# A change to a kernel

A Trainium2 kernel in Tile for eight cores. Each change is traced through the code before it is run; then its result is given, and at the end why.

## The inputs

From the reference program:

~~~python
D_MODEL = 4096
BATCH = 1
SEQ = 256
DEPTH = 1
CTX_LEN = 256
GRID_W = 64
MIX_WIDTH = D_MODEL
RET_WIDTH = MIX_WIDTH // 2
CONV_WIDTH = MIX_WIDTH - RET_WIDTH
RET_HEADS = 8
RET_HEAD_DIM = RET_WIDTH // RET_HEADS
RET_CHUNK = 128
CONV_KERNEL = 31
ROPE_BASE = 10000.0
NORM_EPS = 1e-6
IN_COLS = 4 * RET_WIDTH + 3 * CONV_WIDTH
kernel_name = "hymba_retention_conformer_dit_block"
_drawn_inputs = setup_float32
def setup_float32(seed: int = 0) -> dict:
    key = jax.random.key(0)
    ks = jax.random.split(key, 18)
    f32 = jnp.float32
    nrm = lambda k, s: jax.random.normal(k, s, f32)
    base_decay = jnp.log1p(-(2.0 ** (-5.0 - jnp.arange(RET_HEADS, dtype=f32))))
    return {
        "x": nrm(ks[0], (BATCH, SEQ, D_MODEL)),
        "c": nrm(ks[1], (BATCH, D_MODEL)),
        "ctx": nrm(ks[2], (BATCH, CTX_LEN, D_MODEL)),
        "c_ctx": nrm(ks[3], (D_MODEL,)),
        "ada_w": nrm(ks[4], (DEPTH, D_MODEL, 3 * D_MODEL)) * (0.5 * D_MODEL ** -0.5),
        "ada_b": 0.01 * nrm(ks[5], (DEPTH, 3 * D_MODEL)),
        "pre_norm_g": 1.0 + 0.05 * nrm(ks[6], (DEPTH, D_MODEL)),
        "post_norm_g": 1.0 + 0.05 * nrm(ks[7], (DEPTH, D_MODEL)),
        "w_in": nrm(ks[8], (DEPTH, D_MODEL, IN_COLS)) * (D_MODEL ** -0.5),
        "ret_log_decay_fwd": base_decay[None, :] * (1.0 + 0.1 * nrm(ks[9], (DEPTH, RET_HEADS))),
        "ret_log_decay_bwd": base_decay[None, :] * (1.0 + 0.1 * nrm(ks[10], (DEPTH, RET_HEADS))),
        "ret_gn_g": 1.0 + 0.05 * nrm(ks[11], (DEPTH, RET_WIDTH)),
        "conv_dw_w": nrm(ks[12], (DEPTH, CONV_KERNEL, CONV_WIDTH)) * (CONV_KERNEL ** -0.5),
        "conv_dw_b": 0.01 * nrm(ks[13], (DEPTH, CONV_WIDTH)),
        "conv_ln_g": 1.0 + 0.05 * nrm(ks[14], (DEPTH, CONV_WIDTH)),
        "conv_ln_b": 0.01 * nrm(ks[15], (DEPTH, CONV_WIDTH)),
        "w_out": nrm(ks[16], (DEPTH, MIX_WIDTH, D_MODEL)) * (MIX_WIDTH ** -0.5),
    }
def setup_float32(seed=0):
    import zlib
    import numpy as np
    out = dict(_drawn_inputs(seed))
    spreads = {}
    factors = {'ada_b': 4.012,
     'post_norm_g': 3.779,
     'ret_gn_g': 4.552,
     'conv_dw_b': 8.0,
     'conv_ln_g': 6.079,
     'conv_ln_b': 61.407}
    for name, (base, spread) in spreads.items():
        noise = np.random.default_rng([zlib.crc32(name.encode()), seed]).standard_normal(out[name].shape)
        drawn = base * np.exp(spread * noise) if base else spread * noise
        out[name] = __import__('jax').numpy.asarray(drawn.astype(out[name].dtype))
    for name, factor in factors.items():
        out[name] = (out[name] * factor).astype(out[name].dtype)
    return out
def setup_inputs():
    return {k: jnp.asarray(v).astype(jnp.bfloat16) for k, v in setup_float32(0).items()}
~~~

## The kernel

This version passes the check below.

~~~python
import math
import ml_dtypes
import numpy as np
from concourse import bass, mybir
from concourse.libnrt import PhysicalAddress, get_dma_mask_from_physical, logical_to_physical_core_id
F32 = mybir.dt.float32
BF16 = mybir.dt.bfloat16
Alu = mybir.AluOpType
Act = mybir.ActivationFunctionType
EPS = 1e-6
GROUPS = [list(range(8))]
S8 = ("core_a", "core_b", "hbm")
C_PERM, C_COS, C_SIN = 0, 128, 640
C_N = 1152
C0_ID, C0_SELV, C0_SEL4 = 0, 128, 130
C0_N = 134
def input_shard_spec():
    return {
        "ret_log_decay_fwd": (None, S8),
        "ret_log_decay_bwd": (None, S8),
        "ret_gn_g": (None, S8),
        "conv_dw_w": (None, None, S8),
        "conv_dw_b": (None, S8),
        "conv_ln_g": (None, S8),
        "conv_ln_b": (None, S8),
        "c": (None, S8),
        "c_ctx": (S8,),
        "ada_w": (None, S8, None),
        "w_out": (None, None, S8),
        "post_norm_g": (None, S8),
    }
def _const_tables():
    z = np.zeros((128, C0_N), np.float32)
    z[:, C0_ID:C0_ID + 128] = np.eye(128)
    z[0:32, C0_SELV] = 1.0
    z[32:64, C0_SELV + 1] = 1.0
    for R in range(8):
        for g in range(2):
            z[2 * R + g, C0_SEL4 + g] = 1.0
    t = np.zeros((128, C_N), np.float32)
    for c in range(128):
        t[(c + 64) % 128, C_PERM + c] = 1.0
    tok = np.arange(256, dtype=np.float32)
    pos = [np.floor(tok / 64), tok % 64]
    inv = (10000.0 ** (-np.arange(64, dtype=np.float32) / 64)).astype(np.float32)
    for h in range(2):
        ang = inv[:, None] * pos[h][None, :]
        cs, sn = np.cos(ang), np.sin(ang)
        t[:, C_COS + 256 * h:C_COS + 256 * (h + 1)] = np.concatenate([cs, cs], 0)
        t[:, C_SIN + 256 * h:C_SIN + 256 * (h + 1)] = np.concatenate([-sn, sn], 0)
    return z.astype(ml_dtypes.bfloat16), t.astype(ml_dtypes.bfloat16)
def kernel(tc, ins, outs):
    from contextlib import ExitStack
    with ExitStack() as es:
        _body(tc, ins, outs, es)
def _body(tc, ins, outs, es):
    nc = tc.nc
    ve, ac, pe, gp, sy = nc.vector, nc.scalar, nc.tensor, nc.gpsimd, nc.sync
    out = outs[0]
    x = ins["x"][0].rearrange("(t p) (c r n) -> t p c r n", p=128, c=4, r=8)
    ctx = ins["ctx"][0].rearrange("(t p) (c r n) -> t p c r n", p=128, c=4, r=8)
    ada_w = ins["ada_w"][0].rearrange("(kt p) n -> p kt n", p=128)
    ada_b = ins["ada_b"][0]
    w_in = ins["w_in"][0].rearrange("(kt p) n -> p kt n", p=128)
    w_out = ins["w_out"][0].rearrange("(kt p) n -> p kt n", p=128)
    crow = ins["c"][0].rearrange("(r f) -> r f", f=128)
    ccrow = ins["c_ctx"].rearrange("(r f) -> r f", f=128)
    c0t, c1t = _const_tables()
    c0_d = nc.inline_tensor(c0t, name="consts_a")
    c1_d = nc.inline_tensor(c1t, name="consts_b")
    P = lambda name, bufs=1: es.enter_context(tc.tile_pool(name=name, bufs=bufs))
    pp = P("persist")
    blkp = P("blkp", 19)
    hp = P("hp", 4)
    ep = P("ep", 2)
    tmp = P("tmp", 2)
    latep = P("latep", 4)
    psA = es.enter_context(tc.psum_pool(name="psA", bufs=5))
    psB = es.enter_context(tc.psum_pool(name="psB", bufs=3))
    def T(shape, dt, name):
        return pp.tile(shape, dt, name=name)
    def L(shape, dt, name):
        return latep.tile(shape, dt, name=name, tag="l2k")
    def psb(shape, dt, name):
        return psB.tile(shape, dt, name=name, tag="psB")
    cst0 = T([128, C0_N], BF16, "cst0")
    ac.dma_start(cst0[:], c0_d[:, :])
    v2 = T([8, 128], BF16, "v2")
    vb = T([12, 128], BF16, "vb")
    ac.dma_start(v2[0:4, :], crow)
    ac.dma_start(v2[4:8, :], ccrow)
    DEPTH = 4
    issued, gates = [], []
    def after(ld, ins):
        tc.add_manual_dep(ld.ins, ins.ins.name,
                          mybir.DependencyInfo(mybir.DependencyClass.Sync, mybir.DependencyReason.DATA))
    def bulk(ld):
        if len(issued) >= DEPTH:
            after(ld, issued[-DEPTH])
        for g in gates:
            after(ld, g)
        gates.clear()
        issued.append(ld)
    def blk(view, eng=sy):
        t = blkp.tile([128, 2048], BF16, name="blk", tag="blk")
        a = view.shape[1]
        v = t[:].rearrange("p (a b) -> p a b", a=a)
        for i in range(2):
            s = slice(i * a // 2, (i + 1) * a // 2)
            bulk(eng.dma_start(v[:, s], view[:, s]))
        return v
    def load_ada(c, t, h, eng=sy):
        base = 4096 * t + 1024 * c + 512 * h
        return blk(ada_w[:, :, base:base + 512], eng)
    def load_w(j, kb):
        W[j, kb] = blk(w_in[:, 8 * kb:8 * kb + 8, bass.ds(pid[0] * 256 + 2048 * j, 256)])
    W, ada, pid = {}, {}, []
    xs = T([128, 4, 512], BF16, "xs")
    def load_x(src, g0):
        for t in range(2):
            ld = sy.dma_start(xs[:, g0 + t, :].rearrange("p (c r n) -> p c r n", c=4, r=1), src[t][:, :, bass.ds(pid[0], 1), :])
            if g0 and gates:
                after(ld, gates[0])
    ada[0] = {}
    for h in range(2):
        ada[0][0, h] = load_ada(0, 0, h)
        if h == 0:
            pid.append(sy.partition_id())
            load_x(x, 0)
    brow = ada_b.rearrange("(t c r f) -> t c r f", t=3, c=4, r=8)
    for t in range(2):
        sy.dma_start(vb[4 * t:4 + 4 * t, :].rearrange("c (r f) -> c r f", r=1), brow[t][:, bass.ds(pid[0], 1), :])
    sy.dma_start(vb[8:12, :].rearrange("c (r f) -> c r f", r=1),
                 ins["pre_norm_g"][0].rearrange("(c r f) -> c r f", c=4, r=8)[:, bass.ds(pid[0], 1), :])
    for h in range(2):
        ada[0][1, h] = load_ada(0, 1, h)
    ORD0 = (4, 1, 2, 5, 6, 3, 0)
    ORD = (1, 2, 4, 5, 6, 3, 0)
    load_w(4, 0)
    load_w(1, 0)
    cst = T([128, C_N], BF16, "cst")
    v3 = T([35, 256], BF16, "v3")
    lgr = T([1, 2], BF16, "lgr")
    gbp = T([1, 1024], BF16, "gbp")
    xo = T([128, 2, 512], BF16, "xo")
    ident = cst0[:, C0_ID:C0_ID + 128]
    selv = cst0[:, C0_SELV:C0_SELV + 2]
    perm = cst[:, C_PERM:C_PERM + 128]
    cosT = cst[:, C_COS:C_COS + 512]
    sinT = cst[:, C_SIN:C_SIN + 512]
    H = [hp.tile([128, 8, 512], BF16, name="H", tag="h") for _ in range(4)]
    G = [T([64, 256], BF16, f"G{c}") for c in range(4)]
    sG2 = [T([16, 128], F32, f"sG2{v}") for v in range(2)]
    cc_cm = tc.collective(replica_groups=GROUPS, sems=14,
                          shared_outs=[g[:] for g in sG2] + [g[:] for g in G] + [h[:] for h in H])
    cc = cc_cm.__enter__()
    s_h = [cc.sems[0:2], cc.sems[11:13], cc.sems[2:4], (cc.sems[4], cc.sems[13])]
    s_ss = cc.sems[5:7]
    s_a = cc.sems[7:11]
    ms = tc.manual_schedule(engines={mybir.EngineType.PE})
    ms.__enter__()
    ms2 = tc.manual_schedule(engines={mybir.EngineType.DVE, mybir.EngineType.Activation})
    ms2.__enter__()
    pv = psb([128, 8], BF16, "pv")
    pe.transpose(pv[:], v2[:], ident[0:8, 0:8])
    csM = T([128, 4, 32], BF16, "csM")
    ve.memset(csM[:], 0.0)
    ac.activation(csM[:, :, 0:2], pv[:].rearrange("p (v k) -> p k v", v=2), Act.Silu)
    bT = T([128, 12], F32, "bT")
    def bias_t():
        pvb = psb([128, 12], BF16, "pvb")
        pe.transpose(pvb[:], vb[:], ident[0:12, 0:12])
        ve.tensor_copy(bT[:], pvb[:])
        ve.tensor_scalar_add(bT[:, 4:8], bT[:, 4:8], 1.0)
    cf = T([128, C0_N], F32, "cf")
    ve.tensor_copy(cf[:], cst0[:])
    identf = cf[:, C0_ID:C0_ID + 128]
    mhalf = T([128, 2], F32, "mhalf")
    ve.memset(mhalf[:], -0.5)
    epst = T([128, 1], F32, "epst")
    ve.memset(epst[:], EPS)
    ones = T([128, 128], BF16, "ones")
    ve.memset(ones[:], 1.0)
    onesf = T([128, 128], F32, "onesf")
    ve.memset(onesf[:], 1.0)
    def stats(v):
        ss = tmp.tile([128, 2], F32, name="ss", tag="ss")
        for g in range(2):
            junk = tmp.tile([128, 512], BF16, name="junk", tag="qb")
            ac.activation(junk[:], xs[:, 2 * v + g, :], Act.Square, accum_out=ss[:, g:g + 1])
        pst2 = psb([2, 128], F32, "pst2")
        pe.matmul(pst2[:], lhsT=ss[:], rhs=identf, start=True, stop=True)
        sr2 = tmp.tile([2, 128], F32, name="sr2", tag="sr2")
        ac.copy(sr2[:], pst2[:])
        inc = cc.remote_dma_broadcast_einops(sG2[v][:], sr2[:], remote_sem=s_ss[v], repeat="R p f -> S (R p) f")
        cc.wait_inc(s_ss[v], inc, acquire=[sG2[v][:]])
    stats(0)
    warm = T([128, 1], F32, "warm")
    ac.activation(warm[:], epst[:], Act.Sqrt)
    last_e = [None]
    def ada_mm(c):
        E = ep.tile([128, 8, 2, 128], BF16, name="E", tag="E")
        for t, h in ((0, 0), (0, 1), (1, 0), (1, 1)):
            ps = psb([128, 4, 128], F32, "psada")
            for k in range(4):
                pe.matmul(ps[32 * k:32 * k + 32, :, :], lhsT=csM[:, k, :], rhs=ada[c][t, h][:, k, :],
                          start=True, stop=True, tile_position=(0, 32 * k))
            ve.tensor_copy(E[:, 4 * h:4 * h + 2, t, :], ps[:, 0:2, :])
            last_e[0] = ac.copy(E[:, 4 * h + 2:4 * h + 4, t, :], ps[:, 2:4, :])
        inc = 0
        Ev = E[:].rearrange("p s t q -> p s (t q)")
        for v in range(2):
            inc += cc.remote_dma_broadcast_einops(G[c][32 * v:32 * v + 32, :], Ev[v::32], remote_sem=s_a[c],
                                                  rearrange="R j S f -> S (R j) f")
        cc.wait_inc(s_a[c], inc, acquire=[G[c][:]])
    xT = T([128, 4, 512], BF16, "xT")
    def x_norm(v):
        p4 = psb([128, 2], F32, "p4")
        pe.matmul(p4[:], lhsT=sG2[v][:], rhs=cf[0:16, C0_SEL4:C0_SEL4 + 2], start=True, stop=True)
        rs4 = tmp.tile([128, 2], F32, name="rs4", tag="rs4")
        ac.activation(rs4[:], p4[:], Act.Sqrt, bias=epst[:], scale=1.0 / 4096)
        ve.reciprocal(rs4[:], rs4[:])
        for g in range(2):
            ve.tensor_scalar_mul(xs[:, 2 * v + g, :], xs[:, 2 * v + g, :], rs4[:, g:g + 1])
    def x_transpose(v):
        ps = psb([128, 4, 256], BF16, "pstr")
        for c in range(4):
            for g in range(2):
                pe.transpose(ps[:, c, 128 * g:128 * g + 128], xs[:, 2 * v + g, 128 * c:128 * c + 128], ident)
        ve.tensor_copy(xT[:, 0, 256 * v:256 * v + 256], ps[:, 0, :])
        ac.copy(xT[:, 1:4, 256 * v:256 * v + 256], ps[:, 1:4, :])
    def fold(c):
        ps = psb([128, 2, 2], F32, "psfold")
        for t in range(2):
            pe.matmul(ps[:, t, :], lhsT=G[c][:, 128 * t:128 * t + 128], rhs=selv[0:64, :], start=True, stop=True)
        AS = T([128, 2, 2], F32, f"AS{c}")
        ve.tensor_scalar(AS[:, 1, :], ps[:, 1, :], bT[:, 4 + c:5 + c], bT[:, 8 + c:9 + c], Alu.add, Alu.mult)
        ve.tensor_scalar_add(AS[:, 0, :], ps[:, 0, :], bT[:, c:c + 1])
        hl = tmp.tile([128, 512], BF16, name="hl", tag="hl")
        def mod(v):
            s = slice(256 * v, 256 * v + 256)
            return ve.tensor_scalar(hl[:, s], xT[:, c, s], AS[:, 1, v:v + 1], AS[:, 0, v:v + 1], Alu.mult, Alu.add)
        def send(v):
            sm = s_h[c][v]
            s = slice(256 * v, 256 * v + 256)
            inc = cc.remote_dma_broadcast_einops(H[c][:, :, s], hl[:, s], remote_sem=sm, repeat="R p f -> S p R f")
            cc.wait_inc(sm, inc, acquire=[H[c][:, :, s]])
        if c:
            mod(0)
            send(0)
            mod(1)
            send(1)
        return mod, send
    acc = {g: T([128, 512], F32, f"acc{g}") for g in (0, 1, 2, 3, 4, 5, 6, "kc", "vc")}
    def proj(g, kb):
        j = {"kc": 1, "vc": 2}.get(g, g)
        c0 = 256 if g in ("kc", "vc") else 0
        ps = psA.tile([128, 512], F32, name="psp", tag="psA")
        wt, ht = W[j, kb], H[kb]
        for h in range(2):
            o = ps[:, 256 * h:256 * h + 256]
            for k in range(8):
                if j == 2:
                    pe.matmul(o, lhsT=ht[:, k, c0 + 128 * h:c0 + 128 * h + 128], rhs=wt[:, k, :], start=k == 0, stop=k == 7)
                else:
                    pe.matmul(o, lhsT=wt[:, k, 128 * h:128 * h + 128], rhs=ht[:, k, c0:c0 + 256], start=k == 0, stop=k == 7)
        return ps
    GORD0 = (4, 1, 2, 5, "kc", "vc", 6, 3, 0)
    GORD = (1, 2, "kc", "vc", 4, 5, 6, 3, 0)
    ada_mm(0)
    bias_t()
    gates.append(last_e[0])
    load_x(ctx, 2)
    x_norm(0)
    x_transpose(0)
    mod, send = fold(0)
    gates.append(mod(0))
    for j in ORD0[2:4]:
        load_w(j, 0)
    send(0)
    def tables_a():
        pv3 = psb([128, 2, 36], BF16, "pv3")
        for b in range(2):
            pe.transpose(pv3[:, b, 0:35], v3[:, 128 * b:128 * (b + 1)], ident[0:35, 0:35])
        ve.tensor_copy(v3T[:], pv3[:, :, 0:35])
        ve.tensor_scalar_mul(wch[:], v3T[:, :, 0:31], 0.5)
        plg = psb([128, 2], F32, "plg")
        pe.matmul(plg[:], lhsT=ones[0:1, :], rhs=lgr[:], start=True, stop=True)
        ve.tensor_copy(lgf[:], plg[:])
    v3T = T([128, 2, 35], F32, "v3T")
    wch = T([128, 2, 31], BF16, "wch")
    lgf = T([128, 2], F32, "lgf")
    mask = T([128, 4, 256], F32, "mask")
    ln16 = T([128, 1], F32, "ln16")
    bfb = T([128, 2], F32, "bfb")
    nlgb = T([128, 1], F32, "nlgb")
    D = T([128, 256], F32, "D")
    ve.memset(ln16[:], -math.log(16.0))
    gp.iota(D[:], [[1, 256]], base=0, channel_multiplier=-1, allow_small_or_imprecise_dtypes=True)
    def tables_mask(jt):
        if jt == 0:
            ve.tensor_scalar(bfb[:], lgf[:], 256.0, -math.log(16.0), Alu.mult, Alu.add)
            ve.tensor_scalar_mul(nlgb[:], lgf[:, 1:2], -1.0)
        tt_ = lambda n: tmp.tile([128, 256], F32, name=n, tag="t1k")
        d, p1 = tt_("d"), tt_("p1")
        ve.tensor_scalar_add(d[:], D[:], -128.0 * jt)
        ve.tensor_scalar_max(p1[:], d[:], 0.0)
        ac.activation(mask[:, jt], p1[:], Act.Exp, bias=ln16[:], scale=lgf[:, 0:1])
        p2, e2 = tt_("p2"), tt_("e2")
        ve.tensor_scalar(p2[:], d[:], -1.0, 0.0, Alu.mult, Alu.max)
        ac.activation(e2[:], p2[:], Act.Exp, bias=ln16[:], scale=lgf[:, 1:2])
        ve.tensor_tensor(mask[:, jt], mask[:, jt], e2[:], Alu.add)
        ne, dd = tt_("ne"), tt_("dd")
        ve.tensor_scalar(ne[:], D[:], 128.0 * jt, 1.0 / 16.0, Alu.not_equal, Alu.mult)
        ve.tensor_tensor(mask[:, jt], mask[:, jt], ne[:], Alu.subtract)
        ve.tensor_scalar_add(dd[:], D[:], -128.0 * jt)
        ac.activation(mask[:, 2 + jt], dd[:], Act.Exp, bias=bfb[:, 0:1], scale=lgf[:, 0:1])
        e3 = tt_("e3")
        ac.activation(e3[:], dd[:], Act.Exp, bias=bfb[:, 1:2], scale=nlgb[:])
        ve.tensor_tensor(mask[:, 2 + jt], mask[:, 2 + jt], e3[:], Alu.add)
    dg = T([128, 2, 31, 128], BF16, "dg")
    def build_dg(b, i):
        s = slice(8 * i, min(31, 8 * i + 8))
        n = s.stop - s.start
        ve.tensor_tensor(dg[:, b, s], wch[:, b, s].unsqueeze(2).to_broadcast([128, n, 128]),
                         ident.unsqueeze(1).to_broadcast([128, n, 128]), Alu.mult)
    def store(g, kb, ps):
        if kb == 0:
            ac.copy(acc[g][:], ps[:])
        else:
            ve.tensor_tensor(acc[g][:], ps[:], acc[g][:], Alu.add)
    for kb in range(3):
        for i, g in enumerate(GORD if kb else GORD0):
            if i == 0:
                ada[kb + 1] = {}
                for t, h in ((0, 0), (0, 1), (1, 0), (1, 1)):
                    ada[kb + 1][t, h] = load_ada(kb + 1, t, h)
                for j in (ORD[2:] if kb else ORD0[4:]):
                    load_w(j, kb)
                if kb == 1:
                    sy.dma_start(v3[0:31, :], ins["conv_dw_w"][0])
                    sy.dma_start(v3[31:32, :], ins["conv_dw_b"][:, :])
                    sy.dma_start(v3[32:33, :], ins["conv_ln_g"][:, :])
                    sy.dma_start(v3[33:34, :], ins["conv_ln_b"][:, :])
                    sy.dma_start(v3[34:35, :], ins["ret_gn_g"][:, :])
                    sy.dma_start(lgr[:, 0:1], ins["ret_log_decay_fwd"][:, :])
                    sy.dma_start(lgr[:, 1:2], ins["ret_log_decay_bwd"][:, :])
                    sy.dma_start(gbp[:, 512:1024], ins["post_norm_g"][:, :])
                for j in (ORD[:2] if kb < 2 else (4, 5)):
                    load_w(j, kb + 1)
            store(g, kb, proj(g, kb))
            if kb == 0 and i == 0:
                stats(1)
            if kb == 0 and i == 1:
                x_norm(1)
            if kb == 0 and i == 2:
                x_transpose(1)
                mod(1)
                send(1)
            if i == (3 if kb else 4):
                ada_mm(kb + 1)
            if i == (5 if kb else 6):
                fold(kb + 1)
            if kb == 1 and i == 6:
                tables_a()
            if kb == 2 and i in (6, 7):
                tables_mask(i - 6)
            if kb == 1 and i > 6:
                build_dg(0, i - 7)
            if kb == 2 and (i < 3 or i > 5):
                n = i + 2 if i < 3 else i - 1
                build_dg(n // 4, n % 4)
    ms2.__exit__(None, None, None)
    for j in (6, 3, 0, 1, 2):
        load_w(j, 3)
    after(sy.dma_start(cst[:], c1_d[:, :]), issued[-1])
    wo = {}
    def load_wo(b):
        wo[b] = blk(w_out[:, 4 * b:4 * b + 4, :])
    cc_cm.__exit__(None, None, None)
    stG = L([8, 512], F32, "stG")
    Gg = T([32, 512], BF16, "Gg")
    Mc = hp.tile([128, 8, 512], BF16, name="Mc", tag="h")
    Mr = hp.tile([128, 8, 2, 256], BF16, name="Mr", tag="h")
    cc_cm = tc.collective(replica_groups=GROUPS, sems=5, shared_outs=[stG[:], Gg[:], Mc[:], Mr[:]])
    cc = cc_cm.__enter__()
    def fin(g):
        return proj(g, 3)
    psa = fin(4)
    ve.tensor_tensor(acc[4][:], psa[:], acc[4][:], Alu.add)
    psb_ = fin(5)
    ve.tensor_tensor(acc[5][:], psb_[:], acc[5][:], Alu.add)
    ac.activation(acc[5][:], acc[5][:], Act.Tanh, scale=0.5)
    up = T([128, 2, 288], BF16, "up")
    ve.memset(up[:, :, 0:16], 0.0)
    ve.memset(up[:, :, 270:288], 0.0)
    for b in (1, 0):
        s = slice(256 * b, 256 * b + 256)
        ve.scalar_tensor_tensor(up[:, b, 15:271], acc[5][:, s], 1.0, acc[4][:, s], Alu.add, Alu.mult)
    for b in range(4, 6):
        load_wo(b)
    gblk = {}
    def load_gate(b):
        gblk[b] = blk(ada_w[:, :, 8192 + 512 * b:8192 + 512 * b + 512])
    ps6 = fin(6)
    ve.tensor_tensor(acc[6][:], ps6[:], acc[6][:], Alu.add)
    sgc = acc[6]
    ac.activation(sgc[:], acc[6][:], Act.Silu)
    pc = psA.tile([128, 512], F32, name="pc", tag="psA")
    yc = L([128, 2, 512], BF16, "yc")
    for b in range(2):
        s = slice(256 * b, 256 * b + 256)
        for t in range(31):
            pe.matmul(pc[:, s], lhsT=dg[:, b, t, :], rhs=up[:, b, t:t + 256], start=t == 0, stop=t == 30)
        ac.activation(yc[:, 0, s], pc[:, s], Act.Identity, bias=v3T[:, b, 31:32])
        ac.activation(yc[:, 1, s], pc[:, s], Act.Square, bias=v3T[:, b, 31:32])
    ps3 = fin(3)
    ve.tensor_tensor(acc[3][:], ps3[:], acc[3][:], Alu.add)
    sgr = acc[3]
    ac.activation(sgr[:], acc[3][:], Act.Silu)
    kT = T([128, 2, 512], BF16, "kT")
    vv = T([128, 2, 512], BF16, "vv")
    qT = T([128, 2, 256], BF16, "qT")
    def rope_a(ps, a):
        qb = tmp.tile([128, 512], BF16, name="qb", tag="qr")
        ve.tensor_tensor(qb[:], ps[:], a[:], Alu.add)
        return qb
    def rope_b(qb, dst):
        pr = psA.tile([128, 512], F32, name="pr", tag="psA")
        for h in range(2):
            pe.matmul(pr[:, 256 * h:256 * h + 256], lhsT=perm, rhs=qb[:, 256 * h:256 * h + 256], start=True, stop=True)
        t1 = tmp.tile([128, 512], BF16, name="t1", tag="qb")
        ve.tensor_tensor(t1[:], qb[:], cosT, Alu.mult)
        t2 = tmp.tile([128, 512], BF16, name="t2", tag="qb")
        ve.tensor_tensor(t2[:], pr[:], sinT, Alu.mult)
        ve.tensor_tensor(dst, t1[:].rearrange("p (h t) -> p h t", h=2), t2[:].rearrange("p (h t) -> p h t", h=2), Alu.add)
    Eg = [ep.tile([128, 8, 256], BF16, name="Eg", tag="E") for _ in range(2)]
    def gate_mm(b):
        psg = psb([128, 512], F32, "psg")
        for k in range(4):
            pe.matmul(psg[32 * k:32 * k + 32, :], lhsT=csM[:, k, :], rhs=gblk[b][:, k, :],
                      start=True, stop=True, tile_position=(0, 32 * k))
        for i in range(2):
            ac.copy(Eg[i][:, b, :], psg[:, 256 * i:256 * i + 256])
    pst = psb([1, 512], F32, "pst")
    for w in range(2):
        for b in range(2):
            pe.matmul(pst[:, 256 * w:256 * w + 256], lhsT=ones[:, 0:1], rhs=yc[:, w, 256 * b:256 * b + 256], start=b == 0, stop=b == 1)
    st1 = L([1, 512], F32, "st1")
    ac.copy(st1[:], pst[:])
    inc = cc.remote_dma_broadcast_einops(stG[:], st1[:], remote_sem=cc.sems[0], repeat="R p f -> S (R p) f")
    cc.wait_inc(cc.sems[0], inc, acquire=[stG[:]])
    for b in range(6, 8):
        load_wo(b)
    for b in range(8):
        load_gate(b)
    after(sy.dma_start(gbp[:, 0:512], ada_b[bass.ds(pid[0] * 512 + 8192, 512)].unsqueeze(0)), issued[-1])
    after(sy.dma_start(xo[:], ins["x"][0].rearrange("(t p) n -> p t n", p=128)[:, :, bass.ds(pid[0] * 512, 512)]), issued[-1])
    qq = rope_a(fin(0), acc[0])
    gate_mm(0)
    gate_mm(1)
    qk = rope_a(fin(1), acc[1])
    rope_b(qq, qT[:])
    gate_mm(2)
    gate_mm(3)
    def meanvar(p, n, name):
        mv = T([128, 2, 2], F32, name + "mv")
        ve.tensor_scalar_mul(mv[:], p[:], 1.0 / n)
        var = T([128, 2], F32, name + "var")
        ve.tensor_tensor(var[:], mv[:, 0, :], mv[:, 0, :], Alu.mult)
        ve.tensor_tensor(var[:], mv[:, 1, :], var[:], Alu.subtract)
        ve.tensor_scalar(var[:], var[:], 0.0, EPS, Alu.max, Alu.add)
        gp.tensor_tensor(mv[:, 1, :], var[:], mhalf[:], Alu.pow)
        ve.tensor_tensor(mv[:, 0, :], mv[:, 0, :], mv[:, 1, :], Alu.mult)
        dia = L([128, 2, 2, 128], F32, name + "dia")
        rep = psb([128, 2, 256], F32, name + "rep")
        mv_gn[0] = mv
        return dia, rep
    mv_gn = [None]
    def replicate(dia, rep, mv, tt):
        for w in range(2):
            ve.tensor_scalar_mul(dia[:, tt, w, :], identf, mv[:, 1 - w, tt:tt + 1])
        pe.matmul(rep[:, :, 128 * tt:128 * tt + 128], lhsT=onesf[:], rhs=dia[:, tt], start=True, stop=True)
    bc2 = lambda t, w: t[:, w, :].unsqueeze(1).to_broadcast([128, 2, 256])
    h2 = lambda t: t[:].rearrange("p (h t) -> p h t", h=2)
    pstc = psb([128, 2, 2], F32, "pstc")
    for w in range(2):
        for tt in range(2):
            pe.matmul(pstc[:, w, tt:tt + 1], lhsT=stG[:, 256 * w + 128 * tt:256 * w + 128 * tt + 128], rhs=onesf[0:8, 0:1], start=True, stop=True)
    dia, rep = meanvar(pstc, 2048.0, "ln")
    ps = fin("kc")
    ve.tensor_tensor(kT[:, :, 256:512], ps[:].rearrange("p (h t) -> p h t", h=2),
                     acc["kc"][:].rearrange("p (h t) -> p h t", h=2), Alu.add)
    rope_b(qk, kT[:, :, 0:256])
    for tt in range(2):
        replicate(dia, rep, mv_gn[0], tt)
    z = acc[4][:].rearrange("p (h t) -> p h t", h=2)
    ve.tensor_tensor(z, h2(yc[:, 0]), bc2(rep, 0), Alu.mult)
    ve.tensor_tensor(z, z, bc2(rep, 1), Alu.subtract)
    for b in range(2):
        ac.activation(z[:, b], z[:, b], Act.Silu, bias=v3T[:, b, 33:34], scale=v3T[:, b, 32:33])
    mixc = T([128, 512], BF16, "mixc")
    ve.tensor_tensor(h2(mixc), z, h2(sgc), Alu.mult)
    def gather_mix(M, m, sm):
        inc = cc.remote_dma_broadcast_einops(M[:], m[:], remote_sem=sm, repeat="R p f -> S p R f")
        cc.wait_inc(sm, inc, acquire=[M[:]])
    gather_mix(Mc, mixc, cc.sems[1])
    gate_mm(4)
    gate_mm(5)
    ps = fin(2)
    ve.tensor_tensor(vv[:, 0], ps[:], acc[2][:], Alu.add)
    gate_mm(6)
    gate_mm(7)
    PT = L([128, 4, 256], BF16, "PT")
    for jh in range(2):
        ps = psA.tile([128, 512], F32, name="pss", tag="psA")
        for j2 in range(2):
            jt = 2 * jh + j2
            for h in range(2):
                pe.matmul(ps[:, 256 * j2:256 * j2 + 256], lhsT=kT[:, h, 128 * jt:128 * jt + 128], rhs=qT[:, h, :],
                          start=h == 0, stop=h == 1)
        ve.tensor_tensor(PT[:, 2 * jh:2 * jh + 2, :], ps[:].rearrange("p (j t) -> p j t", j=2), mask[:, 2 * jh:2 * jh + 2, :], Alu.mult)
    inc = 0
    for i in range(2):
        inc += cc.remote_dma_broadcast_einops(Gg[:, 256 * i:256 * i + 256], Eg[i][0::32], remote_sem=cc.sems[3],
                                              rearrange="R j S f -> S (R j) f")
    cc.wait_inc(cc.sems[3], inc, acquire=[Gg[:]])
    ps = fin("vc")
    ve.tensor_tensor(vv[:, 1], ps[:], acc["vc"][:], Alu.add)
    for b in range(0, 4):
        load_wo(b)
    pr = psA.tile([128, 512], F32, name="pret", tag="psA")
    for e in range(2):
        for jt in range(4):
            src = vv[:, jt // 2, 256 * (jt % 2) + 128 * e:256 * (jt % 2) + 128 * e + 128]
            pe.matmul(pr[:, 256 * e:256 * e + 256], lhsT=src, rhs=PT[:, jt, :], start=jt == 0, stop=jt == 3)
    rt = L([128, 2, 512], BF16, "rt")
    ve.tensor_copy(rt[:, 0], pr[:])
    ac.activation(rt[:, 1], pr[:], Act.Square)
    pstg = psb([128, 2, 2], F32, "pstg")
    for w in range(2):
        for tt in range(2):
            for e in range(2):
                pe.matmul(pstg[:, w, tt:tt + 1], lhsT=rt[:, w, 256 * e + 128 * tt:256 * e + 128 * tt + 128], rhs=ones[:, 0:1],
                          start=e == 0, stop=e == 1)
    dia, rep2 = meanvar(pstg, 256.0, "gn")
    z2 = acc[5][:].rearrange("p (h t) -> p h t", h=2)
    mixr = T([128, 2, 2, 128], BF16, "mixr")
    def ret_out(tt):
        ts = slice(128 * tt, 128 * tt + 128)
        replicate(dia, rep2, mv_gn[0], tt)
        bct = lambda w: rep2[:, w, ts].unsqueeze(1).to_broadcast([128, 2, 128])
        ve.tensor_tensor(z2[:, :, ts], h2(rt[:, 0])[:, :, ts], bct(0), Alu.mult)
        ve.tensor_tensor(z2[:, :, ts], z2[:, :, ts], bct(1), Alu.subtract)
        for b in range(2):
            ve.scalar_tensor_tensor(mixr[:, tt, b, :], z2[:, b, ts], v3T[:, b, 34:35], sgr[:, 256 * b + 128 * tt:256 * b + 128 * tt + 128],
                                    Alu.mult, Alu.mult)
        sm = cc.sems[2 if tt == 0 else 4]
        inc = cc.remote_dma_broadcast_einops(Mr[:, :, tt, :], mixr[:, tt].rearrange("p b t -> p (b t)"), remote_sem=sm, repeat="R p f -> S p R f")
        cc.wait_inc(sm, inc, acquire=[Mr[:, :, tt, :]])
    py = [psA.tile([128, 512], F32, name="py", tag="psA") for _ in range(2)]
    def oproj(half, tt, rs=range(8)):
        for R in rs:
            for b in range(2):
                i = 2 * R + b
                w = wo[(4 if half == 0 else 0) + i // 4]
                pe.matmul(py[tt][:], lhsT=Mc[:, R, 256 * b + 128 * tt:256 * b + 128 * tt + 128] if half == 0 else Mr[:, R, tt, 128 * b:128 * b + 128], rhs=w[:, i % 4, :],
                          start=half == 0 and i == 0, stop=half == 1 and i == 15)
    oproj(0, 0)
    ret_out(0)
    oproj(0, 1, range(4))
    ret_out(1)
    oproj(0, 1, range(4, 8))
    cc_cm.__exit__(None, None, None)
    F = [hp.tile([128, 8, 512], BF16, name="F", tag="h") for _ in range(2)]
    sG = [T([8, 128], F32, f"sG{tt}") for tt in range(2)]
    for f in F:
        ve.memset(f[:], 0.0)
    cc_cm = tc.collective(replica_groups=GROUPS, sems=4, shared_outs=[f[:] for f in F] + [s[:] for s in sG])
    cc = cc_cm.__enter__()
    psg2 = psb([128, 512], F32, "psg2")
    pe.matmul(psg2[:], lhsT=ones[0:32, :], rhs=Gg[:], start=True, stop=False)
    pe.matmul(psg2[:], lhsT=ones[0:1, :], rhs=gbp[:, 0:512], start=False, stop=True)
    pgp = psb([128, 512], F32, "pgp")
    pe.matmul(pgp[:], lhsT=ones[0:1, :], rhs=gbp[:, 512:1024], start=True, stop=True)
    pgs = acc[2]
    ac.copy(pgs[:], pgp[:])
    gpr = acc["kc"]
    ve.tensor_tensor(gpr[:], psg2[:], pgs[:], Alu.mult)
    on8c = T([8, 1], F32, "on8c")
    ve.memset(on8c[:], 1.0)
    ssy, pt, rr, fo, sr = {}, {}, {}, {}, {}
    def row_stats(tt):
        sq = tmp.tile([128, 512], BF16, name="sq", tag="qb")
        ssy[tt] = T([128, 1], F32, f"ssy{tt}")
        ac.activation(sq[:], py[tt][:], Act.Square, accum_out=ssy[tt][:])
        ve.tensor_tensor(acc[tt][:], py[tt][:], gpr[:], Alu.mult)
    def row_send(tt):
        pt = psb([1, 128], F32, "pt")
        pe.matmul(pt[:], lhsT=ssy[tt][:], rhs=identf, start=True, stop=True)
        sr = T([1, 128], F32, f"sr{tt}")
        ac.copy(sr[:], pt[:])
        inc = cc.remote_dma_broadcast_einops(sG[tt][:], sr[:], remote_sem=cc.sems[2 * tt], repeat="R p f -> S (R p) f")
        cc.wait_inc(cc.sems[2 * tt], inc, acquire=[sG[tt][:]])
    def row_rs(tt):
        pt2 = psb([128, 1], F32, "pt2")
        pe.matmul(pt2[:], lhsT=sG[tt][:], rhs=on8c[:], start=True, stop=True)
        rr = T([128, 1], F32, f"rr{tt}")
        ac.activation(rr[:], pt2[:], Act.Sqrt, bias=epst[:], scale=1.0 / 4096)
        ve.reciprocal(rr[:], rr[:])
        fo[tt] = T([128, 512], BF16, f"fo{tt}")
        ve.scalar_tensor_tensor(fo[tt][:], acc[tt][:], rr[:], xo[:, tt], Alu.mult, Alu.add)
    def send_home(tt):
        sm = cc.sems[2 * tt + 1]
        for arm in tc.SwitchCoreId([mybir.EngineType.Pool], n=512):
            me = arm.logical % 8
            phys = [logical_to_physical_core_id(arm.logical - me + r, arm.node_id_4, trn_type="TRN2") for r in range(8)]
            masks = [get_dma_mask_from_physical(p, phys[0]) for p in phys]
            home = PhysicalAddress.from_phys(phys[0])
            cc.remote_dma(F[tt][:, me, :], fo[tt][:], remote_sem=sm, pid=home.pnc, routing_id=home.rid, dma_engine_mask=masks[me])
            if me == 0:
                cc.wait_inc(sm, sum(bin(m).count("1") for m in masks), acquire=[F[tt][:]])
    def store_out(tt):
        sy.dma_start(out[0, 128 * tt:128 * tt + 128, :], F[tt][:].rearrange("p r f -> p (r f)"))
    oproj(1, 0)
    row_stats(0)
    oproj(1, 1, range(0, 2))
    row_send(0)
    oproj(1, 1, range(2, 7))
    row_rs(0)
    oproj(1, 1, range(7, 8))
    row_stats(1)
    row_send(1)
    send_home(0)
    store_out(0)
    row_rs(1)
    send_home(1)
    store_out(1)
    cc_cm.__exit__(None, None, None)
    ms.__exit__(None, None, None)
~~~

## The check

Each version is built for the chip and then run in the instruction-level simulator with its race detector on. The run must end, and the outputs must be finite and agree with the reference within bounds. A version can fail by a data race, a semaphore race, a deadlock, NaN or inf, wrong values, a read of memory that it has not written, or a refusal by the build. The simulator fills memory that was never written with NaN and refuses most reads of bytes that still belong to an earlier tile. Tile gives a tile its slot at its first write; tiles of one tag take their slots in the order in which the code first writes them, while other ready work may be reordered; a deadlock over slots is found when the kernel is built.

## Change 1, to the kernel above

~~~diff
--- before.py
+++ after.py
@@ -329,6 +329,7 @@
             ac.copy(acc[g][:], ps[:])
         else:
             ve.tensor_tensor(acc[g][:], ps[:], acc[g][:], Alu.add)
+    stats(1)
     for kb in range(3):
         for i, g in enumerate(GORD if kb else GORD0):
             if i == 0:
@@ -337,7 +338,7 @@
                     ada[kb + 1][t, h] = load_ada(kb + 1, t, h)
                 for j in (ORD[2:] if kb else ORD0[4:]):
                     load_w(j, kb)
-                if kb == 1:
+                if kb == 0:
                     sy.dma_start(v3[0:31, :], ins["conv_dw_w"][0])
                     sy.dma_start(v3[31:32, :], ins["conv_dw_b"][:, :])
                     sy.dma_start(v3[32:33, :], ins["conv_ln_g"][:, :])
@@ -350,26 +351,24 @@
                     load_w(j, kb + 1)
             store(g, kb, proj(g, kb))
             if kb == 0 and i == 0:
-                stats(1)
+                x_norm(1)
             if kb == 0 and i == 1:
-                x_norm(1)
-            if kb == 0 and i == 2:
                 x_transpose(1)
                 mod(1)
                 send(1)
-            if i == (3 if kb else 4):
+            if i == 3:
                 ada_mm(kb + 1)
-            if i == (5 if kb else 6):
+            if i == 5:
                 fold(kb + 1)
-            if kb == 1 and i == 6:
+            if kb == 0 and i == 6:
                 tables_a()
-            if kb == 2 and i in (6, 7):
-                tables_mask(i - 6)
-            if kb == 1 and i > 6:
+            if kb == 0 and i > 6:
                 build_dg(0, i - 7)
-            if kb == 2 and (i < 3 or i > 5):
-                n = i + 2 if i < 3 else i - 1
+            if kb == 1 and i in (0, 1, 4, 6, 7, 8):
+                n = (0, 1, 4, 6, 7, 8).index(i) + 2
                 build_dg(n // 4, n % 4)
+            if kb == 2 and i in (0, 1):
+                tables_mask(i)
     ms2.__exit__(None, None, None)
     for j in (6, 3, 0, 1, 2):
         load_w(j, 3)
@@ -492,6 +491,10 @@
     ve.tensor_tensor(kT[:, :, 256:512], ps[:].rearrange("p (h t) -> p h t", h=2),
                      acc["kc"][:].rearrange("p (h t) -> p h t", h=2), Alu.add)
     rope_b(qk, kT[:, :, 0:256])
+    gate_mm(4)
+    gate_mm(5)
+    ps = fin(2)
+    ve.tensor_tensor(vv[:, 0], ps[:], acc[2][:], Alu.add)
     for tt in range(2):
         replicate(dia, rep, mv_gn[0], tt)
     z = acc[4][:].rearrange("p (h t) -> p h t", h=2)
@@ -505,10 +508,6 @@
         inc = cc.remote_dma_broadcast_einops(M[:], m[:], remote_sem=sm, repeat="R p f -> S p R f")
         cc.wait_inc(sm, inc, acquire=[M[:]])
     gather_mix(Mc, mixc, cc.sems[1])
-    gate_mm(4)
-    gate_mm(5)
-    ps = fin(2)
-    ve.tensor_tensor(vv[:, 0], ps[:], acc[2][:], Alu.add)
     gate_mm(6)
     gate_mm(7)
     PT = L([128, 4, 256], BF16, "PT")
@@ -537,6 +536,15 @@
     rt = L([128, 2, 512], BF16, "rt")
     ve.tensor_copy(rt[:, 0], pr[:])
     ac.activation(rt[:, 1], pr[:], Act.Square)
+    py = [psA.tile([128, 512], F32, name="py", tag="psA") for _ in range(2)]
+    def oproj(half, tt, rs=range(8)):
+        for R in rs:
+            for b in range(2):
+                i = 2 * R + b
+                w = wo[(4 if half == 0 else 0) + i // 4]
+                pe.matmul(py[tt][:], lhsT=Mc[:, R, 256 * b + 128 * tt:256 * b + 128 * tt + 128] if half == 0 else Mr[:, R, tt, 128 * b:128 * b + 128], rhs=w[:, i % 4, :],
+                          start=half == 0 and i == 0, stop=half == 1 and i == 15)
+    oproj(0, 0, range(3))
     pstg = psb([128, 2, 2], F32, "pstg")
     for w in range(2):
         for tt in range(2):
@@ -558,15 +566,7 @@
         sm = cc.sems[2 if tt == 0 else 4]
         inc = cc.remote_dma_broadcast_einops(Mr[:, :, tt, :], mixr[:, tt].rearrange("p b t -> p (b t)"), remote_sem=sm, repeat="R p f -> S p R f")
         cc.wait_inc(sm, inc, acquire=[Mr[:, :, tt, :]])
-    py = [psA.tile([128, 512], F32, name="py", tag="psA") for _ in range(2)]
-    def oproj(half, tt, rs=range(8)):
-        for R in rs:
-            for b in range(2):
-                i = 2 * R + b
-                w = wo[(4 if half == 0 else 0) + i // 4]
-                pe.matmul(py[tt][:], lhsT=Mc[:, R, 256 * b + 128 * tt:256 * b + 128 * tt + 128] if half == 0 else Mr[:, R, tt, 128 * b:128 * b + 128], rhs=w[:, i % 4, :],
-                          start=half == 0 and i == 0, stop=half == 1 and i == 15)
-    oproj(0, 0)
+    oproj(0, 0, range(3, 8))
     ret_out(0)
     oproj(0, 1, range(4))
     ret_out(1)
~~~

### Trace

1. The diff, in order.
   - Hunk 1: `stats(1)` moves to just before `for kb in range(3)`. It touches `xs[:, 2:4]`, tags `qb`, `ss`, `sr2`, `psB`, and `s_ss[1]`.
   - Hunk 2: the loads of `v3`, `lgr` and `gbp[:, 512:1024]` move from kb 1 to kb 0.
   - Hunk 3: `x_norm(1)` goes to i=0; `x_transpose(1)`, `mod(1)`, `send(1)` to i=1. At kb 0, `ada_mm` goes to i=3 and `fold` to i=5. `tables_a` goes to kb 0, i=6. `build_dg` is spread over kb 0 and 1, and `tables_mask` sits at kb 2, i=0,1.
   - Hunks 4 and 5: `gate_mm(4)`, `gate_mm(5)`, `fin(2)` and the `vv[:, 0]` add move ahead of the `ln` `replicate`.
   - Hunks 6 and 7: `py` and `oproj` are defined earlier; `oproj(0, 0)` splits into R 0..2 before `pstg` and R 3..7 before `ret_out(0)`.

2. Early `stats(1)`. It reads `xs[:, 2:4, :]`, which `load_x(ctx, 2)` writes. That call stands before `x_norm(0)`, so the writer precedes. The load is held by `after(ld, gates[0])`, where gates[0] is `last_e[0]` of `ada_mm(0)`, earlier on ACT.
   Can the held-up ACT and PE orders close a cycle? ACT stalls in Square until ctx lands, and PE stalls on `pst2` until Square ends. Neither ctx nor `last_e` needs a later instruction, so both go on. On other cores the same prefix holds.
   Collective call order was `send(0)`, `stats(1)`, `send(1)`, `ada_mm(1)`, `fold(1)`, and it still is. `s_ss[1]` keeps one use with its own `wait_inc`.

3. kb 0, first trips. i=0: proj 4 on the first half of `H[0]` (`ht[:, k, 0:256]`), then `x_norm(1)` reads `sG2[1]` acquired in `stats(1)`. i=1: proj 1, then `x_transpose(1)` fills `xT[:, :, 256:512]`, `mod(1)` fills `hl[:, 256:512]`, and `send(1)` fills the ctx half of `H[0]`. i=4 is "kc" with c0=256: it reads that half, sent at i=1.
   `mod` still names fold(0)'s closure, because `fold(kb + 1)` discards its result. `fold(1)` at i=5 reads both halves of `xT` and `G[1]`, acquired by `ada_mm(1)` at i=3. `ada[1]` is issued at i=0. `E` has two slots, and `ada_mm(1)` takes the second. Order holds at every read.

4. `psB`, three slots. Does an earlier first write ever wait on a later reader? The PE order is now `psfold` pair, `pst2`, `p4`, `pstr`, four `psada`, `psfold`, `pv3`, `plg`. Each is read by DVE or ACT lines written before the next tile's first PE write, and those engines are in the code's order too. The slot a fourth tile needs is freed by earlier code, so no cycle forms. The same holds for `psA`, as each `proj` is followed by its `store`.

5. Early v3 loads. Would they wait on a `blk` slot whose release needs `tables_a`? Blocks before them: ada[0] 4, w(4,0) and w(1,0) make 6, w(2,0) and w(5,0) make 8, ada[1] makes 12, w(6,0), w(3,0), w(0,0) make 15. After them w(1,1) and w(2,1) make 17, below 19. No slot has to be reused before them, and the `issued[-DEPTH]` waits point backwards. Therefore `tables_a` at i=6 gets `v3` and `lgr`. `v3`, `lgr`, `gbp` are persistent tiles with one name each, so the earlier write displaces nothing.

6. `build_dg` coverage. kb 0: i=7 gives (0,0), i=8 gives (0,1). kb 1: indices 0..5 of (0,1,4,6,7,8) give n=2..7, that is (0,2), (0,3), (1,0), (1,1), (1,2), (1,3). All eight calls occur once, with the last of each b covering taps 24..30. `wch` is written at kb 0, i=6, before i=7. All DVE writers of `dg` precede the conv matmuls.

7. `tables_mask(0)` at kb 2, i=0 sets `bfb` and `nlgb` from `lgf` (kb 0); jt=1 follows at i=1. Tag `t1k` has two slots: d and p1 fill both, p2 takes p1's after its Exp, e2 takes d's after p2 is computed. ne and dd follow the frees of p2 and e2, and e3 takes ne's slot, free after the subtract. This chain is internal to the function, so moving it changes no release. Outside the function, `mask` is first read at `PT`, far later.

8. Moved gate work. Does `rep` lose its slot or its values? `rep` is obtained in `meanvar` but takes a slot at its first write, which is now after both `psg` tiles. `pstc` frees after the `mv` scaling, `psg` after two `ac.copy`. `mv_gn[0]` is still the `ln` one, since the `gn` `meanvar` comes later. `ps = fin(2)` rebinds `ps` only after the kT add for "kc" has been coded. `vv[:, 0]` reads `acc[2]`, which `pgs` overwrites only in the last collective.
   The PE order of `gate_mm` and `fin` among themselves is the same, so `blk` releases are too: by gate 7 the live blocks are at most w(1,3), w(2,3), wo 4..7 and eight gates, 14 of 19; wo 0..3 make 18.

9. Split `oproj`. Trips R=0..2: i=0..5, so `wo[4]` and `wo[5]`, both loaded long before; `start` is True only at i=0. Later R=3..7: i=6..15, `start` False, `wo[5]`..`wo[7]`. The Trainium skill's PSUM page says `first_mm` clears bits over the whole bank on the quadrants written; could `pstg`, with its own starts in between, clear py[0]'s bits? `pstg` is in pool `psB` and `py` in `psA`, and a PSUM tile is padded to a bank, so its clears stay away from py[0]. No `start` recurs in py[0] until stop at half 1, i=15.
   `psA`: `pss`, `pss`, "vc", `pret` and py[0] are five, and the older ones are read out by then.

10. Cross-core wait on Mc. PE now stops at `oproj(0, 0, range(3))` before `pstg`. Does Mc from any peer need that peer's `pstg` or later? `mixc` needs `rep` (PE, earlier), `z`, `sgc` and DVE/ACT work with no reader of `pstg`. `gather_mix` and the Gg send precede `ret_out`, and Gg needs the eight `gate_mm` calls, of which `gate_mm(7)` is the last. Every peer's PE reaches its part first, so there is no loop. The Mc read follows `acquire=[M[:]]`, which orders it.

11. Operands: no new op, dtype or shape appears; `Mr` and `Mc` exist before `oproj` is defined. SBUF size is unchanged, since no tile is added.

12. Weighing. No fault was met. The riskiest new access is the early PE read of `Mc` into py[0] before `pstg`, closed by `cc.wait_inc(sm, inc, acquire=[M[:]])` together with all of `mixc`'s producers lying earlier on PE. Next is `tables_a` at kb 0, closed by the v3 loads moving to kb 0 with it. The forecast is a pass.

Verdict before the run: it passes the check (chance of passing: 90 in 100).

### Result

The version passed the check.

## Why change 1 passed

A near version read memory that it had not written, or went out of bounds:

~~~text
concourse.bass_interp.WorkerFailure: Worker process crashed during simulation: 1 (exit code 1), 2 (exit code 1), 4 (exit code 1), 5 (exit code 1), 6 (exit code 1), 7 (exit code 1), 8 (exit code 1)
Worker 1 raised RuntimeError: Attempt to read data for sbuf tensor lgr_152 (id: 18) accessed memory that's uninitialized
(The other workers' errors are in this exception's `raised`, and on stderr.)
~~~

From that version to this one:

~~~diff
--- before.py
+++ after.py
@@ -339,5 +339,5 @@
                 for j in (ORD[2:] if kb else ORD0[4:]):
                     load_w(j, kb)
-                if kb == 1:
+                if kb == 0:
                     sy.dma_start(v3[0:31, :], ins["conv_dw_w"][0])
                     sy.dma_start(v3[31:32, :], ins["conv_dw_b"][:, :])
~~~

The place that could most easily have broken is `tables_a()`, now called at kb 0, i=6. It transposes `v3` and multiplies by `rhs=lgr[:]`, so both must be loaded by then. The line that keeps it right is `if kb == 0:` over `sy.dma_start(v3[0:31, :], ...)` and the two `lgr` loads. That branch runs at kb 0, i=0, six trips before the call.

The near version differs only in that line: it reads `if kb == 1:`. There the `lgr` loads are coded after the kb 0 call, so the reader has no earlier writer to depend on. The message says the read of `lgr_152` "accessed memory that's uninitialized". It does not name the instruction; likely it is the `plg` matmul, the only printed reader of `lgr`. Why `lgr` and not `v3` is named, the message does not show.

The rule, from the code and the message: a read depends only on writes coded before it, and the simulator refuses most reads of bytes never written. In the kernel before the change both loads and call stood at kb 1, at i=0 and i=6. The early `Mc` read is kept right by `acquire=[M[:]]`: `cc.wait_inc` holds no engine, but later reads of `Mc` wait for the count.

On a chip. No chip run of this version is shown, and a pass in the simulator leaves that open.

The trace in hindsight. Step 5 decided it: the `v3` and `lgr` loads sit at kb 0, i=0, ahead of `tables_a` at i=6, with 15 blocks issued before them and 17 after w(1,1) and w(2,1), under 19 slots. Recounted, these hold, as do the eight `build_dg` calls of step 6 and the i=0..5 and i=6..15 trips of step 9. Step 8's count is one short: all eight `load_gate` calls are coded before `fin(0)`, so w(0,3) can be live as well, which makes 15 blocks at the load of gate 7 and, if none is released, 19 with wo 0..3. That still fits the 19 slots, so its conclusion stands. Step 12 ranked the `Mc` read first and this one second; the near run shows the second was the live risk. The pass settles, for the simulator, the doubts over cycles in steps 2, 4 and 10. No step leaned on left-out lines.

To carry over. When a call that consumes loaded tables moves to an earlier trip of an unrolled loop, check that the condition guarding its loads moved too, so that every load is coded before the first read.
